# A change to a kernel

A Trainium2 kernel in raw Bass. Each change is traced through the code before it is run; then its result is given, and at the end why.

## The inputs

From the reference program:

~~~python
D_MODEL = 1024
BATCH = 1
SEQ = 512
DEPTH = 2
GRID_W = 64
CTX_LEN = 256
EPS = 1e-6
F32 = jnp.float32
HEAD_DIM = 64
GROUP_W = D_MODEL // 2
D_FF = 256 * ((8 * D_MODEL // 3 + 255) // 256)
N_MOD = 9
NA_HEADS = GROUP_W // HEAD_DIM
NA_WIN_R = 8
NA_WIN_C = 16
NA_QBLK = 16
NA_STRIP = NA_QBLK + NA_WIN_C
SSD_HEADS = GROUP_W // HEAD_DIM
SSD_P = HEAD_DIM
SSD_GROUPS = 2
SSD_STATE = 128
SSD_CONV = 4
SSD_CHUNK = 128
SSD_CONV_CH = GROUP_W + 2 * SSD_GROUPS * SSD_STATE
LRU_W = GROUP_W
LRU_BLOCKS = LRU_W // HEAD_DIM
LRU_BS = LRU_W // LRU_BLOCKS
LRU_CONV = 4
LRU_C = 8.0
DIFF_HEADS = GROUP_W // (2 * HEAD_DIM)
DIFF_QBLK = 128
ROPE_BASE = 10000.0
AB_SPLITS = (GROUP_W, GROUP_W, GROUP_W, GROUP_W, SSD_CONV_CH, 2 * SSD_HEADS)
AB_IN = sum(AB_SPLITS)
CD_SPLITS = (LRU_W, LRU_W, GROUP_W, GROUP_W, GROUP_W)
CD_IN = sum(CD_SPLITS)
kernel_name = 'hybrid_na_ssd_rglru_diffattn_prefix_dit'
~~~

The reference program's inputs, by name, type and shape:

~~~text
x: float32 [1, 512, 1024]
c: float32 [1, 1024]
ctx: float32 [1, 256, 1024]
c_ctx: float32 [1024]
w_mod: float32 [2, 1024, 9216]
b_mod: float32 [2, 9216]
norm_g: float32 [2, 3, 1024]
ffn_w1: float32 [2, 2, 1024, 2816]
ffn_w3: float32 [2, 2, 1024, 2816]
ffn_w2: float32 [2, 2, 2816, 1024]
ab_w_in: float32 [1, 1024, 3088]
ab_w_out: float32 [1, 1024, 1024]
na_q_g: float32 [1, 64]
na_k_g: float32 [1, 64]
na_rpb: float32 [1, 8, 15, 31]
ssd_conv_w: float32 [1, 4, 1024]
ssd_conv_b: float32 [1, 1024]
ssd_dt_bias: float32 [1, 2, 8]
ssd_a_log: float32 [1, 2, 8]
ssd_d: float32 [1, 8]
ssd_norm_g: float32 [1, 512]
cd_w_in: float32 [1, 1024, 2560]
cd_w_out: float32 [1, 1024, 1024]
lru_conv_w: float32 [1, 4, 512]
lru_conv_b: float32 [1, 512]
lru_wa: float32 [1, 2, 8, 64, 64]
lru_ba: float32 [1, 2, 512]
lru_wx: float32 [1, 2, 8, 64, 64]
lru_bx: float32 [1, 2, 512]
lru_lambda: float32 [1, 2, 512]
diff_q_g: float32 [1, 64]
diff_k_g: float32 [1, 64]
diff_lambda: float32 [1, 4, 64]
diff_subln_g: float32 [1, 128]
~~~

## The kernel

This version passes the check below. Parts that the changes do not touch are left out, as marked.

~~~python
from contextlib import ExitStack
import numpy as np
import concourse.bass as bass
import concourse.mybir as mybir
from concourse.alu_op_type import AluOpType as ALU
F32 = mybir.dt.float32
F32R = mybir.dt.float32r
ACT = mybir.ActivationFunctionType
AX = mybir.AxisListType
P = 128
D = 1024
NLAT, NCTX = 512, 256
# ... lines 13 to 58 left out
def build(nc, dr, upto=99):
    ctx = ExitStack()
    with ctx:
# ... lines 62 to 135 left out
        SET = (TB, SQ)
        sL = [[at(f"sL{s}{d}", [P, 512], SET[s] + 512 * d) for d in range(2)] for s in range(2)]
        sE = [[at(f"sE{s}{d}", [P, 512], SET[s] + 1024 + 512 * d) for d in range(2)] for s in range(2)]
# ... lines 139 to 177 left out
        G = [ctx.enter_context(nc.psum_tensor(f"G{s}", [P, 1024], F32)) for s in range(2)]
# ... lines 179 to 181 left out
        def sem(name):
            return ctx.enter_context(nc.semaphore(name))
# ... lines 184 to 225 left out
        r_mm, d_ready, l_ready, e_ready, m_ready, xdt_ready, y_mm, y_read, gz_done = (
            sem(n) for n in ("r_mm", "d_ready", "l_ready", "e_ready", "m_ready", "xdt_ready", "y_mm", "y_read", "gz_done"))
# ... lines 228 to 335 left out
        def _(pe):
# ... lines 337 to 340 left out
            def gemm_step(slot, k, nk, rh, rl, segs):
                W, L = wh[slot][:, k * P:(k + 1) * P], wl[slot][:, k * P:(k + 1) * P]
                for a, b, _s in segs:
                    pe.matmul(G[slot][:, a:b], W, rh[:, k, a:b], start=(k == 0), stop=False)
                for a, b, _s in segs:
                    pe.matmul(G[slot][:, a:b], W, rl[:, k, a:b], start=False, stop=False)
                for a, b, _s in segs:
                    mm = pe.matmul(G[slot][:, a:b], L, rh[:, k, a:b], start=False, stop=(k == nk - 1))
# ... lines 349 to 421 left out
            def na_pe():
# ... lines 423 to 436 left out
                def scores(u):
                    h, bank = u % 8, G[0][:, 512 * (u % 2):512 * (u % 2) + 512]
# ... lines 439 to 455 left out
                def turn(u):
# ... lines 457 to 459 left out
                    for c in range(4):
                        mm = pe.transpose(G[1][:, 512 * (u % 2) + P * c:512 * (u % 2) + P * c + P],
# ... lines 462 to 468 left out
                        pe.wait_ge(o_read, u - 1)
                    for c in range(4):
                        if u < 32:
                            g, w_, first, last = (2 * (u // 8) + c if c < 2 else 6 + c), 0, c == 0, c == 3
                        else:
                            g, w_, first, last = 8 + c % 2, c // 2, c % 2 == 0, c % 2 == 1
                        mm = pe.matmul(o[:, 64 * w_:64 * w_ + 64], nsT[u % 2][:, P * c:P * c + P],
                                       vtile(g)[:, 64 * h:64 * h + 64], start=first, stop=last)
                    mm.then_inc(pv_done, 1)
                def turn_out(gi):
                    pe.wait_ge(o_read, min(8 * gi + 8, NU))
                    if gi >= 2:
                        pe.wait_ge(na_cat, gi - 1)
                    else:
                        pe.wait_ge(vs_ready, 10)
                    for c in range(4):
                        mm = pe.transpose((B6, B7)[gi % 2][:, P * c:P * c + P], onorm[gi % 2][:, P * c:P * c + P],
                                          cst("ident"))
                    mm.then_inc(ot_done, 1)
                pe.wait_ge(kq_done, 8)
                for it in range(NU + 4):
                    if it < NU:
                        scores(it)
                    if it < 4:
                        pe.wait_ge(vs_ready, 10)
                        for _q in range(2):
                            pe.matmul(B7[:, 0:384], cst("ident"), con[:, 0:384], start=True, stop=True)
                    if 0 <= it - 2 < NU:
                        turn(it - 2)
                    if 0 <= it - 3 < NU:
                        values(it - 3)
                    if it >= 12 and (it - 12) % 8 == 0 and (it - 12) // 8 < 4:
                        turn_out((it - 12) // 8)
                turn_out(4)
                turn_out(5)
            def ssd_pe():
                pe.wait_ge(cv_ready, 8)
                for q in range(9):
                    if q < 2:
                        pe.wait_ge(na_cat, 5 + q)
                    else:
                        pe.wait_ge(tk_ready, q - 1)
                    for c in range(4):
                        tt = q if q < 6 else 2 * (q - 6) + c // 2
                        src = cv[:, c if q < 6 else 4 + c % 2, P * tt:P * tt + P]
                        mm = pe.transpose((B6, B7)[q % 2][:, P * c:P * c + P], src, cst("ident"))
                    mm.then_inc(tk_done, 1)
                pe.wait_ge(dt_set, 1)
                pe.wait_ge(o_read, NU)
                aout = NP[:, 0:96].rearrange("p (t c) -> p t c", c=16)
                pe.matmul(aout[:, :, 0:8], cst("trif"), dA[:, :, 0:8], start=True, stop=True)
                pe.matmul(aout[:, :, 8:16], cst("trib"), dA[:, :, 8:16], start=True, stop=True)
                pe.matmul(NP[:, 512:608], cst("ones"), dA[:].rearrange("p t c -> p (t c)"), start=True, stop=True
                          ).then_inc(acs_mm, 1)
                pe.wait_ge(tk_ready, 9)
                pe.wait_ge(pt_ready, NU)
                for s in range(5):
                    for d in range(2):
                        e = 2 * s + d
                        tt = (FWD_SEQ, BWD_SEQ)[d][s]
                        pe.wait_ge(xw_ready, e + 1)
                        if s:
                            pe.wait_ge(h_set, e - 1)
                        for g in range(2):
                            mm = pe.matmul(G[1][:, 512 * d + 256 * g:512 * d + 256 * g + 256],
                                           bst[:, tt, P * g:P * g + P], xw[e % 2][:, 256 * g:256 * g + 256],
                                           start=True, stop=True)
                        mm.then_inc(st_mm, 1)
                def prep_y(u):
                    tt, g, st = u // 2, u % 2, u % 2
                    if u < 2:
                        if u == 0:
                            pe.wait_ge(tk_ready, 9)
                            pe.wait_ge(p_ready, NU)
# ... lines 543 to 549 stand in the diff
                    for d in range(2):
                        for hh_ in range(4):
                            col = 8 * d + 4 * g + hh_
                            mm = pe.matmul(G[st][:, 512 * d + P * hh_:512 * d + P * hh_ + P],
                                           dA[:, tt, col:col + 1].to_broadcast([P, P]), cst(("trif", "trib")[d]),
                                           start=True, stop=True)
                    mm.then_inc(r_mm, 1)
                def y(u):
                    tt, g, st = u // 2, u % 2, u % 2
                    pe.wait_ge(m_ready, 2 * (u + 1))
                    pe.wait_ge(xdt_ready, 4 * (u + 1))
                    if u == 0:
                        pe.wait_ge(tm_set, 1)
                        pe.wait_ge(dend_set, 2)
                        pe.wait_ge(h_set, 10)
                    if g == 0 and tt >= 2:
                        pe.wait_ge(y_read, tt - 1)
                    for hh_ in range(4):
                        h = 4 * g + hh_
                        o = NP[64 * (h % 2):64 * (h % 2) + 64, 512 * (tt % 2) + P * (h // 2):512 * (tt % 2) + P * (h // 2) + P]
                        terms = [(xdt[st][d][:, 64 * hh_:64 * hh_ + 64], sL[st][d]) for d in range(2)]
                        for d in range(2):
                            pos = (FWD_SEQ, BWD_SEQ)[d].index(tt)
                            if pos:
                                terms.append((hst[d][pos - 1][:, 64 * h:64 * h + 64], sE[st][d]))
                        for q, (lh, rh_) in enumerate(terms):
                            mm = pe.matmul(o, lh, rh_[:, P * hh_:P * hh_ + P], start=(q == 0), stop=(q == len(terms) - 1))
                    mm.then_inc(y_mm, 1)
                prep_y(0)
                for u in range(12):
                    if u + 1 < 12:
                        prep_y(u + 1)
                    y(u)
                pe.wait_ge(y_read, 6)
                for c in range(4):
                    pe.wait_ge(gsq_done, c + 1)
                    for a, e, _s in SEGS:
                        mm = pe.matmul(NP[:, a:e], cst("ones"), sqg[c % 2][:, a:e], start=(c == 0), stop=(c == 3))
                    mm.then_inc(gn_sum, 1)
            def ab_out_pe():
                def ready(k):
                    if k == 0:
# ... lines 592 to 598 stand in the diff
            def ab_pe():
                norm(1, SEGS)
                ab_in_pe()
                na_pe()
                ssd_pe()
                ab_out_pe()
            def cd_in_pe():
                for c in range(CD_IN_T):
                    if c == 0:
                        gemm_pair(CD, xh, xl, SEGS, lambda k: pe.wait_ge(xn_ready, 32 + k + 1))
                    if c >= 2:
                        gemm(CD + c, c % 2, (CD + c) // 2, KC, xh, xl, LSEG if 8 <= c < 12 or c >= 16 else SEGS)
                    if 4 <= c < 7:
                        for tt in (2 * c - 8, 2 * c - 7):
                            if tt >= 2:
                                pe.wait_ge(v2_ready, tt - 1)
                            if tt == 0:
                                for s in range(2):
                                    pe.wait_ge(psum_free[s], (CD + 4) // 2)
                            for q in range(4):
                                mm = pe.transpose((B6, B7)[tt % 2][:, P * q:P * q + P], vT2[:, q, P * tt:P * tt + P],
                                                  cst("ident"))
                            mm.then_inc(v2_done, 1)
                    i = c - 5
                    if 0 <= i < 8:
                        pe.wait_ge(kq_sq, 8 + i + 1)
                        pe.wait_ge(kq_ln, 8 + i)
                        for a, e, _s in (SEGS if i < 4 else LSEG):
                            mm = pe.matmul(NP[:, a:e], cst("blk"), sq[i % 2][:, a:e], start=True, stop=True)
                        mm.then_inc(kq_sum, 1)
                    i = c - 7
                    if 0 <= i < 8:
                        pe.wait_ge(kq_done, 8 + i + 1)
                        if i < 2:
                            pe.wait_ge(v2_ready, 6)
                        else:
                            pe.wait_ge(t2_set, i - 1)
                        src = k2[:, i, 0:NLAT] if i < 4 else q2[:, i - 4, :]
                        pe.matmul((B6, B7)[i % 2], cst("swap"), src, start=True, stop=True).then_inc(rope_mm, 1)
            def cd_mid_pe():
                for s in range(2):
                    pe.wait_ge(psum_free[s], CDO // 2)
                pe.wait_ge(lruw_landed, 16)
                pe.wait_ge(rope_done, 8)
                def gates(p_):
                    if p_:
                        pe.wait_ge(p2_ready, 8 * p_)
                    else:
                        pe.wait_ge(cv_ready, 12)
                    for d in range(2):
                        for g in range(2):
                            if d:
                                pe.wait_ge(gate_sig, 4 * p_ + 1 + g)
                            for a, e, _s in SEGS:
                                mm = pe.matmul(G[g][:, a:e], lruw[:, 8 * g + 4 * d + p_, :], xc[:, p_, a:e],
                                               start=True, stop=True)
                            mm.then_inc(gate_mm, 1)
                def scores(a):
                    qt, h = a // 4, a % 4
                    for s in range(2):
                        if a % 4 == 0:
                            pe.wait_ge(gate_sig, 4 * (a // 4) + 3 + s)
                        else:
                            pe.wait_ge(p2_ready, 2 * a + s - 1)
                        hp = slice(64 * s, 64 * s + 64)
                        for b_, e, _s in SEGS:
                            mm = pe.matmul(G[s][:, b_:e], q2[hp, h, P * qt:P * qt + P], k2[hp, h, b_:e], start=True, stop=True)
                        mm.then_inc(s2_done, 1)
                def turn(a):
                    pe.wait_ge(w_done, a + 1)
                    if a:
                        pe.wait_ge(wt_ready, a)
                    for k in range(NT):
                        mm = pe.transpose(NP[:, P * k:P * k + P], wb[a % 2][:, P * k:P * k + P], cst("ident"))
# ... lines 673 to 713 left out
            for j in PE_MINI:
# ... lines 715 to 718 left out
                for k in range(KC):
                    mm = pe.matmul(G[0][:, 2 * j:2 * j + 2], mini[j][:, k * P:(k + 1) * P], sc[:, k, :],
# ... lines 721 to 740 left out
        def _(act):
# ... lines 742 to 762 left out
            def up(b, hb, look, mods, ns):
                def pair(i, nk, mods=None, more=False):
# ... lines 765 to 768 left out
                    act.activation(g1s[:, 0:ns], G[0][:, 0:ns], ACT.Silu).then_inc(psum_free[0], 1)
# ... lines 770 to 802 left out
            def norm(n, ns):
# ... lines 804 to 807 left out
                act.activation(rstd[:, 0:ns], sq[0][:, 0:ns], ACT.Exp, scale=-0.5).then_inc(rstd_ready, 1)
# ... lines 809 to 819 left out
            def ab_in_act():
                def rs(i):
# ... lines 822 to 828 left out
                    act.activation(rstd[:], ssq[:], ACT.Exp, scale=-0.5).then_inc(kq_rs, 1)
                def silu_conv(i):
                    act.wait_ge(conv_done, i + 1)
                    for a, e, o in ((0, NLAT, 0), (NLAT, T, 3)):
                        ins = act.activation(cv[:, i, a:e], cb[i % 2][:, a + o:e + o], ACT.Silu,
                                             bias=pr("scb")[:, i:i + 1])
                    ins.then_inc(cv_ready, 1)
                for c in range(AB_IN_T):
                    t, s = AB + c, c % 2
                    split_hi(t + 2, s, (t + 2) // 2, KC)
                    if c == 3:
                        act.wait_ge(wdt_landed, 16)
                        act.activation(wdh[:], wdt[:], ACT.Copy).then_inc(wdt_hi, 1)
                        act.activation(ea[:, 0, :], pr("alog"), ACT.Exp).then_inc(dt_exp, 1)
                    if 4 <= c < 12:
                        i = c - 4
                        act.wait_ge(psum_free[s], t // 2 + 1)
                        if i >= 2:
                            act.wait_ge(kq_sum, i - 1)
                        act.activation(sq[i % 2][:], kq[:, i, :], ACT.Square).then_inc(kq_sq, 1)
                        if i:
                            rs(i - 1)
                    if c == 12:
                        rs(7)
                        act.wait_ge(pad_zero, 1)
                    if 12 <= c < 20:
                        i = c - 12
                        act.wait_ge(mm_done, t + 1)
                        if i >= 2:
                            act.wait_ge(conv_done, i - 1)
                        act.activation(pad[i % 2][:, 2:2 + NLAT], G[s][:, 0:NLAT], ACT.Copy)
                        act.activation(pad[i % 2][:, 517:517 + NCTX], G[s][:, NLAT:T], ACT.Copy).then_inc(psum_free[s], 1)
                        if i:
                            silu_conv(i - 1)
                    if c == 14:
                        act.wait_ge(dt_abs, 1)
                        act.activation(dte[:], dtu[:], ACT.Exp, scale=-1.0).then_inc(dt_exp, 1)
                    if c == 20:
                        silu_conv(7)
                    if c >= 20:
                        act.wait_ge(mm_done, t + 1)
                        act.activation(zs[:, c - 20, :], G[s][:, 0:T], ACT.Silu).then_inc(psum_free[s], 1)
            def na_act():
                for g in range(10):
                    act.wait_ge(vt_done, g + 1)
                    act.activation(vtile(g), (B6, B7)[g % 2], ACT.Copy).then_inc(vs_ready, 1)
                def expo(u):
                    act.wait_ge(nmax_ready, u + 1)
                    if u >= 2:
                        act.wait_ge(tr_done, u - 1)
                    st = nst[:, u % 4, :]
                    if u < 32:
                        act.activation(nsP[u % 2][:], nsS[u % 2][:], ACT.Exp, bias=st[:, 0:1], accum_out=st[:, 2:3]
                                       ).then_inc(p_ready, 1)
                    else:
                        for w_ in range(2):
                            r = slice(256 * w_, 256 * w_ + 256)
                            ins = act.activation(nsP[u % 2][:, r], G[0][:, 512 * (u % 2) + 256 * w_:512 * (u % 2) + 256 * w_ + 256],
                                                 ACT.Exp, bias=st[:, w_:w_ + 1], accum_out=st[:, 2 + w_:3 + w_])
                        ins.then_inc(p_ready, 1)
                def copy_pt(u):
                    act.wait_ge(tr_done, u + 1)
                    if u >= 2:
                        act.wait_ge(pv_done, u - 1)
                    act.activation(nsT[u % 2][:], G[1][:, 512 * (u % 2):512 * (u % 2) + 512], ACT.Copy).then_inc(pt_ready, 1)
                def out_hi(gi):
                    act.wait_ge(ot_done, gi + 1)
                    src = (B6, B7)[gi % 2].rearrange("p (c t) -> p c t", c=4)
                    act.activation(cat_view(xh, gi), src if gi >= 4 else src.rearrange("p c (r w) -> p c r w", w=16),
                                   ACT.Copy).then_inc(cat_hi, 1)
                for it in range(NU + 4):
                    if it < NU:
                        expo(it)
                    if 0 <= it - 2 < NU:
                        copy_pt(it - 2)
                    if it >= 13 and (it - 13) % 8 == 0 and (it - 13) // 8 < 4:
                        out_hi((it - 13) // 8)
                out_hi(4)
                out_hi(5)
            def ssd_act():
                for q in range(9):
                    act.wait_ge(tk_done, q + 1)
                    dst = xst[:, q, :] if q < 6 else bst[:, 2 * (q - 6):2 * (q - 6) + 2, :].rearrange("p t c -> p (t c)")
                    act.activation(dst, (B6, B7)[q % 2], ACT.Copy).then_inc(tk_ready, 1)
                act.wait_ge(tm_set, 1)
                act.activation(dend[:], tm[:], ACT.Exp).then_inc(dend_set, 1)
# ... lines 915 to 928 stand in the diff
                    if c >= 2:
                        act.wait_ge(gn_sum, c - 1)
                    act.activation(sqg[c % 2][:], gy[:, c, :], ACT.Square).then_inc(gsq_done, 1)
                act.wait_ge(gn_sum, 4)
                act.activation(lng[:], NP[:, 0:T], ACT.Ln, bias=eps[:, 0:1], scale=1.0 / 512).then_inc(gn_ln, 1)
                act.wait_ge(gn_ln, 1)
                act.activation(rsg[:], lng[:], ACT.Exp, scale=-0.5).then_inc(gn_rs, 1)
                for c in range(4):
                    act.wait_ge(vg_ready, c + 1)
                    act.activation(xh[:, 4 + c, :], vg[c % 2][:], ACT.Copy).then_inc(gcat_hi, 1)
            def cd_in_act():
                def rs(i):
                    ns = T if i < 4 else NLAT
                    act.wait_ge(kq_sum, 8 + i + 1)
                    act.wait_ge(kq_rs, 8 + i)
                    act.activation(ssq[:, 0:ns], NP[:, 0:ns], ACT.Ln, bias=eps[:, 0:1], scale=1.0 / HD).then_inc(kq_ln, 1)
                    act.wait_ge(kq_ln, 8 + i + 1)
                    act.wait_ge(kq_done, 8 + i)
                    act.activation(rstd[:, 0:ns], ssq[:, 0:ns], ACT.Exp, scale=-0.5).then_inc(kq_rs, 1)
                def add_bias(i):
                    act.wait_ge(conv_done, 8 + i + 1)
                    for a, e, o in ((0, NLAT, 0), (NLAT, T, 3)):
                        ins = act.activation(xc[:, i, a:e], cb[i % 2][:, a + o:e + o], ACT.Identity,
                                             bias=pr("lcb")[:, i:i + 1])
                    ins.then_inc(cv_ready, 1)
                for c in range(CD_IN_T):
                    t, s = CD + c, c % 2
                    split_hi(t + 2, s, (t + 2) // 2, KC)
                    if c == 2:
                        act.wait_ge(dl_set, 1)
                        act.activation(coef[:, 1, :], coef[:, 0, :], ACT.Exp, scale=-1.0).then_inc(coef_exp, 1)
                        act.wait_ge(dl_set, 3)
                        act.activation(dl[:, 2:4], dl[:, 0:2], ACT.Exp).then_inc(dl_exp, 1)
                    if 4 <= c < 7:
                        for tt in (2 * c - 8, 2 * c - 7):
                            act.wait_ge(v2_done, tt + 1)
                            act.activation(vtok[:, tt, :], (B6, B7)[tt % 2], ACT.Copy).then_inc(v2_ready, 1)
                    if 4 <= c < 12:
                        i = c - 4
                        act.wait_ge(psum_free[s], t // 2 + 1)
                        if i >= 2:
                            act.wait_ge(kq_sum, 8 + i - 1)
                        if i < 4:
                            act.activation(sq[i % 2][:], k2[:, i, :], ACT.Square).then_inc(kq_sq, 1)
                        else:
                            act.activation(sq[i % 2][:, 0:NLAT], q2[:, i - 4, :], ACT.Square).then_inc(kq_sq, 1)
                        if i:
                            rs(i - 1)
                    if c == 12:
                        rs(7)
                        act.wait_ge(pad_zero, 2)
                    if 12 <= c < 16:
                        i = c - 12
                        act.wait_ge(mm_done, t + 1)
                        if i >= 2:
                            act.wait_ge(conv_done, 8 + i - 1)
                        act.activation(pad[i % 2][:, 2:2 + NLAT], G[s][:, 0:NLAT], ACT.Copy)
                        act.activation(pad[i % 2][:, 517:517 + NCTX], G[s][:, NLAT:T], ACT.Copy).then_inc(psum_free[s], 1)
                        if i:
                            add_bias(i - 1)
                    if c == 16:
                        add_bias(3)
                    if c >= 16:
                        act.wait_ge(mm_done, t + 1)
                        act.activation(gate[:, c - 16, :], G[s][:, 0:NLAT], ACT.Gelu_apprx_tanh).then_inc(psum_free[s], 1)
            def cd_mid_act():
                act.wait_ge(coef_set, 1)
                def gates(p_):
                    for d in range(2):
                        for g, (dst, bias) in enumerate(((lR, "lba"), (lI, "lbx"))):
                            act.wait_ge(gate_mm, 4 * p_ + 2 * d + g + 1)
                            if p_:
                                act.wait_ge(lru_h, p_)
                            act.activation(dst[d][:], G[g][:, 0:T], ACT.Sigmoid, bias=pr(bias)[:, 4 * d + p_:4 * d + p_ + 1]
                                           ).then_inc(gate_sig, 1)
                def decay(p_):
                    for d in range(2):
                        e = 4 * d + p_
                        act.wait_ge(gate_sig, 4 * p_ + 2 * d + 1)
                        act.activation(lA[d][:], lR[d][:], ACT.Exp, scale=coef[:, 6, e:e + 1]).then_inc(lru_a, 1)
# ... lines 1009 to 1017 left out
                def att(a):
                    if a < NA2:
                        for s in range(2):
# ... lines 1021 to 1023 left out
                            act.activation(pb[a % 2][s][:], G[s][:, 0:T], ACT.Exp, bias=st2[:, a % 4, s:s + 1],
# ... lines 1025 to 1051 left out
                act.activation(hrs[:], hsq[:, 1, :], ACT.Exp, scale=-0.5).then_inc(rr_ready, 1)
# ... lines 1053 to 1091 left out
        def _(dve):
            chained = [0]
            def chain(ins):
                chained[0] += 1
                ins.then_inc(dve_chain, 1)
# ... lines 1097 to 1118 left out
            def up(b, hb, look, mods, ns):
                def pair(i, nk):
# ... lines 1121 to 1127 left out
                    dve.tensor_tensor(hf[:, 0:ns], g1s[:, 0:ns], G[1][:, 0:ns], ALU.mult).then_inc(psum_free[1], 1)
# ... lines 1129 to 1141 left out
            def down(d, look, same, n, segs):
                for i in range(DOWN // 2):
                    for s in range(2):
                        t = d + 2 * i + s
                        dve.wait_ge(mm_done, t + 1)
                        for a, b, c in segs:
                            j = 2 * i + s
                            ins = dve.scalar_tensor_tensor(x[:, j, a:b], G[s][:, a:b], modG[:, n, j, c:c + 1],
                                                           x[:, j, a:b], ALU.mult, ALU.add)
                        ins.then_inc(psum_free[s], 1)
# ... lines 1152 to 1184 left out
            def norm(n, segs):
# ... lines 1186 to 1193 left out
                for j in range(KC):
# ... lines 1195 to 1198 left out
                    for a, b, c in segs:
                        ins = dve.tensor_scalar(yn[j % 2][:, a:b], vn[j % 2][:, a:b], modA[:, n, j, c:c + 1],
                                                M[:, c0 + j, c:c + 1], ALU.mult, ALU.add)
                    ins.then_inc(aff_done, 1)
# ... lines 1203 to 1219 left out
            def ab_in_dve():
# ... lines 1221 to 1227 left out
                def conv(i):
# ... lines 1229 to 1233 left out
                    for k in range(4):
                        tap = pr("scw")[:, 4 * i + k:4 * i + k + 1]
                        if k == 0:
                            ins = dve.tensor_scalar(dst[:], src[:, 0:771], tap, None, ALU.mult)
                        else:
                            ins = dve.scalar_tensor_tensor(dst[:], src[:, k:k + 771], tap, dst[:], ALU.mult, ALU.add)
                        if k < 3:
                            ins.then_inc(conv_tap, 1)
                            dve.wait_ge(conv_tap, 3 * i + k + 1)
                    ins.then_inc(conv_done, 1)
                for c in range(AB_IN_T):
                    t, s = AB + c, c % 2
                    if c < 12:
                        dve.wait_ge(mm_done, t + 1)
                        dst = vT[:, c, :] if c < 4 else kq[:, c - 4, :]
                        if c < 8:
                            dve.tensor_copy(dst, G[s][:, 0:T]).then_inc(psum_free[s], 1)
                        else:
                            dve.tensor_copy(dst[:, 0:NLAT].rearrange("p (n r c) -> p n r c", n=4, c=16),
                                            G[s][:, 0:NLAT].rearrange("p (r n c) -> p n r c", n=4, c=16))
                            dve.tensor_copy(dst[:, NLAT:T], G[s][:, NLAT:T]).then_inc(psum_free[s], 1)
# ... lines 1255 to 1258 left out
                    if c == 4:
                        dve.wait_ge(qg_set, 2)
                        for s_ in range(2):
                            ins = dve.memset(pad[s_][:], 0.0)
                        ins.then_inc(pad_zero, 1)
# ... lines 1264 to 1283 left out
            def na_dve():
# ... lines 1285 to 1294 left out
                def biased_max(u):
                    dve.wait_ge(s_done, u + 1)
                    st, bank = nst[:, u % 4, :], G[0][:, 512 * (u % 2):512 * (u % 2) + 512]
                    if u == 0:
                        dve.wait_ge(vs_ready, 10)
                    if u < 32:
# ... lines 1301 to 1305 left out
                        dve.tensor_reduce(st[:, 0:1], nsS[u % 2][:], AX.X, ALU.max, negate=True).then_inc(nmax_ready, 1)
                    else:
                        dve.tensor_reduce(st[:, 0:2], bank.rearrange("p (w k) -> p w k", w=2), AX.X, ALU.max, negate=True
                                          ).then_inc(nmax_ready, 1)
                def scale_out(u):
                    h, st = u % 8, nst[:, u % 4, :]
                    nw = 1 if u < 32 else 2
                    dve.wait_ge(p_ready, u + 1)
                    dve.reciprocal(st[:, 4:4 + nw], st[:, 2:2 + nw]).then_inc(inv_ready, 1)
# ... lines 1315 to 1318 left out
                    for w_ in range(nw):
                        o = NP[:, 512 * (u % 2) + 64 * w_:512 * (u % 2) + 64 * w_ + 64]
                        ins = dve.tensor_scalar(onorm[(u // 8 + w_) % 2][:, 64 * h:64 * h + 64], o, st[:, 4 + w_:5 + w_], None,
                                                ALU.mult)
                    ins.then_inc(o_read, 1)
                def out_lo(gi):
                    dve.wait_ge(cat_hi, gi + 1)
                    src = (B6, B7)[gi % 2].rearrange("p (c t) -> p c t", c=4)
                    if gi < 4:
                        for c in range(4):
                            ins = dve.tensor_tensor(cat_view(xl, gi)[:, c], src[:, c].rearrange("p (r w) -> p r w", w=16),
                                                    cat_view(xh, gi)[:, c].bitcast(F32), ALU.subtract)
                    else:
                        ins = dve.tensor_tensor(cat_view(xl, gi), src, cat_view(xh, gi).bitcast(F32), ALU.subtract)
                    ins.then_inc(na_cat, 1)
# ... lines 1334 to 1342 left out
            def ssd_dve():
# ... lines 1344 to 1350 left out
                for s in range(5):
                    for d in range(2):
# ... lines 1353 to 1363 left out
                        bank = G[1][:, 512 * d:512 * d + 512]
# ... lines 1365 to 1368 left out
                def decays(u):
                    tt, g, st = u // 2, u % 2, u % 2
                    dve.wait_ge(r_mm, u + 1)
                    if u >= 2:
                        dve.wait_ge(y_mm, u - 1)
                    for d in range(2):
                        dve.tensor_tensor(cbm[st][d][:], (B6, B7)[st][:, 0:P], cst(("trif", "trib")[d]), ALU.mult
                                          ).then_inc(cb_set, 1)
                    for d in range(2):
                        for hh_ in range(4):
                            col = 8 * d + 4 * g + hh_
                            r = slice(P * hh_, P * hh_ + P)
                            dve.tensor_scalar(sL[st][d][:, r], G[st][:, 512 * d + P * hh_:512 * d + P * hh_ + P],
                                              acs[:, tt, col:col + 1], 0.0, ALU.subtract, ALU.min).then_inc(d_ready, 1)
                def weights(u):
                    tt, g, st = u // 2, u % 2, u % 2
                    v3 = lambda ap: ap.rearrange("p (h i) -> p h i", h=4)
                    dve.wait_ge(cb_set, 2 * (u + 1))
                    for d in range(2):
                        dve.wait_ge(l_ready, 2 * u + d + 1)
                        dve.tensor_tensor(v3(sL[st][d][:]), v3(sL[st][d][:]),
                                          cbm[st][d][:].unsqueeze(1).to_broadcast([P, 4, P]), ALU.mult).then_inc(m_ready, 1)
                def read_y(tt):
                    dve.wait_ge(y_mm, 2 * tt + 2)
                    for c in range(4):
                        ins = dve.scalar_tensor_tensor(gy[:, c, P * tt:P * tt + P], cv[:, c, P * tt:P * tt + P],
# ... lines 1395 to 1397 left out
                    ins.then_inc(y_read, 1)
# ... lines 1399 to 1416 left out
            def cd_in_dve():
# ... lines 1418 to 1441 left out
                def conv(i):
# ... lines 1443 to 1447 left out
                    for k in range(4):
                        tap = pr("lcw")[:, 4 * i + k:4 * i + k + 1]
                        if k == 0:
                            ins = dve.tensor_scalar(dst[:], src[:, 0:771], tap, None, ALU.mult)
                        else:
                            ins = dve.scalar_tensor_tensor(dst[:], src[:, k:k + 771], tap, dst[:], ALU.mult, ALU.add)
                        if k < 3:
                            ins.then_inc(conv_tap, 1)
                            dve.wait_ge(conv_tap, 24 + 3 * i + k + 1)
                    ins.then_inc(conv_done, 1)
                for c in range(CD_IN_T):
                    t, s = CD + c, c % 2
                    if c < 12:
                        dve.wait_ge(mm_done, t + 1)
                        if c < 8:
                            dve.tensor_copy(vT2[:, c, :] if c < 4 else k2[:, c - 4, :], G[s][:, 0:T]).then_inc(psum_free[s], 1)
                        else:
                            dve.tensor_copy(q2[:, c - 8, :], G[s][:, 0:NLAT]).then_inc(psum_free[s], 1)
# ... lines 1466 to 1476 left out
                    if c == 4:
                        for s_ in range(2):
                            ins = dve.memset(pad[s_][:], 0.0)
                        ins.then_inc(pad_zero, 1)
# ... lines 1481 to 1486 left out
            def cd_mid_dve():
# ... lines 1488 to 1519 left out
                def att(a):
# ... lines 1521 to 1525 left out
                    if a < NA2:
                        for s in range(2):
                            dve.wait_ge(s2_done, 2 * a + s + 1)
                            dve.tensor_reduce(st2[:, a % 4, s:s + 1], G[s][:, 0:T], AX.X, ALU.max, negate=True
                                              ).then_inc(max2_ready, 1)
                    if 1 <= a <= NA2:
                        b = a - 1
                        st = st2[:, b % 4, :]
# ... lines 1534 to 1536 left out
                        dve.reciprocal(st[:, 4:6], st[:, 2:4]).then_inc(inv_ready, 1)
                        dve.wait_ge(inv_ready, NU + 2 * b + 1)
                        dve.scalar_tensor_tensor(st[:, 6:7], st[:, 5:6], dl[:, 5:6], st[:, 2:3], ALU.mult, ALU.mult
# ... lines 1540 to 1543 left out
                        dve.scalar_tensor_tensor(wb[b % 2][:], pb[b % 2][1][:], st[:, 6:7], pb[b % 2][0][:], ALU.mult, ALU.add
# ... lines 1545 to 1586 left out
            pairs = G[0][:, 0:4 * KC].rearrange("p (t s) -> p t s", s=2)
# ... lines 1588 to 1601 left out
                down(ABO, KC if upto >= 2 else 0, KC, 1, SEGS)
            if upto >= 2:
                prep(2, 20)
                norm(2, SEGS)
                ffn(1, 2, BASE["ffn1"], KC, 20, SEGS)
                prep(3, 40)
                norm(3, SEGS)
                ffn(2, 3, BASE["ffn2"], KC if upto >= 3 else 0, None, SEGS)
            if upto >= 3:
                prep(4, 40)
                norm(4, SEGS)
                cd_in_dve()
                cd_mid_dve()
                down(CDO, KC, KC, 4, LSEG)
                prep(5, 40)
                norm(5, LSEG)
                ffn(3, 5, BASE["ffn3"], 0, None, LSEG)
        @block.gpsimd
        def _(pool):
            def add_squares(n, ns):
                for j in range(KC - 1):
                    pool.wait_ge(sq_done, 8 * n + j + 1)
                    if j == 0:
                        pool.tensor_copy(ssq[:, 0:ns], sq[0][:, 0:ns]).then_inc(ssq_acc, 1)
                    else:
                        pool.wait_ge(ssq_acc, 7 * n + j)
                        pool.tensor_tensor(ssq[:, 0:ns], ssq[:, 0:ns], sq[j % 2][:, 0:ns], ALU.add
                                           ).then_inc(ssq_acc, 1)
            def norm(n, ns):
                add_squares(n, ns)
                pool.wait_ge(rstd_ready, n + 1)
                for j in range(1, KC):
                    if j >= 2:
                        pool.wait_ge(aff_done, 8 * n + j - 1)
                    pool.tensor_tensor(vn[j % 2][:, 0:ns], x[:, j, 0:ns], rstd[:, 0:ns], ALU.mult
                                       ).then_inc(v_ready, 1)
            def prod_mods(it0):
                with pool.Fori(0, FH - 1) as i:
                    for j in range(3):
                        pool.wait_ge(mod_dot, i * 3 + (3 * it0 + j + 1))
                        pool.tensor_tensor(mraw[:, j, :], mraw[:, j, :], scb[:, 1, :], ALU.mult).then_inc(mod_prod, 1)
            def ab_pool():
                pool.wait_ge(rb_landed, 16 * ROWS)
                pool.wait_ge(mask_landed, 16)
                pool.wait_ge(bm_zero, 2)
                for u in range(32):
                    n, h = u // 8, u % 8
                    if u >= 2:
                        pool.wait_ge(na_biased, u - 1)
                    row = rb[:, h, 16 - STRIP_OFF[n]:48 - STRIP_OFF[n]]
                    win = bass.AP(tensor=row.tensor, offset=row.offset, ap=[row.ap[0], [RPB_ROW, ROWS], [1, 32]])
                    pool.tensor_tensor(bm[u % 2][:, 0:256].rearrange("p (r c) -> p r c", c=32), win,
                                       namask[:, (0, 1, 1, 2)[n], :].rearrange("p (r c) -> p r c", c=32), ALU.add
                                       ).then_inc(bm_ready, 1)
                pool.wait_ge(dw_set, 1)
                pool.wait_ge(tk_ready, 9)
                for e in range(10):
                    d, tt = e % 2, (FWD_SEQ, BWD_SEQ)[e % 2][e // 2]
                    if e >= 2:
                        pool.wait_ge(st_mm, e - 1)
                    pool.tensor_tensor(xw[e % 2][:].rearrange("p (h q) -> p h q", q=64),
                                       xst[:, tt, :].rearrange("p (h q) -> p h q", q=64),
                                       heads(dend[:, tt, 8 * d:8 * d + 8], 8, 64), ALU.mult).then_inc(xw_ready, 1)
                def gate(tt):
                    pool.wait_ge(y_read, tt + 1)
                    tk = slice(P * tt, P * tt + P)
                    pool.tensor_tensor(gy[:, :, tk], gy[:, :, tk], zs[:, :, tk], ALU.mult).then_inc(gz_done, 1)
                for u in range(12):
                    tt, g, st = u // 2, u % 2, u % 2
                    if u == 0:
                        pool.wait_ge(na_cat, 6)
                    if u >= 2:
                        pool.wait_ge(y_mm, u - 1)
                    for d in range(2):
                        pool.tensor_tensor(xdt[st][d][:].rearrange("p (h q) -> p h q", q=64),
# ... lines 1677 to 1684 stand in the diff
                    if g == 1 and tt >= 1:
                        gate(tt - 1)
                gate(5)
            def cd_pool():
                pool.wait_ge(rope_landed, 16)
                for i in range(8):
                    pool.wait_ge(kq_done, 8 + i + 1)
                    pool.wait_ge(dl_set, 3)
                    if i >= 2:
                        pool.wait_ge(rope_done, i - 1)
                    src = k2[:, i, 0:NLAT] if i < 4 else q2[:, i - 4, :]
                    pool.tensor_tensor(t1b[i % 2][:], src, rope[:, 0, :], ALU.mult).then_inc(t1_ready, 1)
                for p_ in range(4):
                    for d in range(2):
                        pool.wait_ge(gate_sig, 4 * p_ + 2 * d + 2)
                        pool.tensor_tensor(lI[d][:], lI[d][:], xc[:, p_, :], ALU.mult).then_inc(lru_ix, 1)
                    for d in range(2):
                        pool.wait_ge(lru_a, 2 * p_ + d + 1)
                        pool.tensor_tensor(lX[d][:], lA[d][:], lA[d][:], ALU.mult).then_inc(lru_a2, 1)
                    for d in range(2):
                        pool.wait_ge(lru_q, 2 * p_ + d + 1)
                        pool.wait_ge(lru_ix, 2 * p_ + d + 1)
                        pool.tensor_tensor(lI[d][:], lI[d][:], lR[d][:], ALU.mult).then_inc(lru_b, 1)
            norm(0, T)
            prod_mods(0)
            prod_mods(10)
            if upto >= 1:
                norm(1, T)
                ab_pool()
            if upto >= 2:
                norm(2, T)
                prod_mods(20)
                prod_mods(30)
                norm(3, T)
            if upto >= 3:
                norm(4, T)
                cd_pool()
                norm(5, NLAT)
def host_arrays(a):
    f = np.float32
    def tiles(w_, cols=None):
        k, n = w_.shape
        return np.ascontiguousarray(w_.reshape(k // P, P, n // P, P).transpose(2, 1, 0, 3)).reshape(n // P, P, k)
    def vec(v):
        return np.asarray(v).reshape(-1, P).T
    out = {}
    xt = np.concatenate([a["x"][0], a["ctx"][0]], axis=0).T
    out["x"] = np.ascontiguousarray(xt.reshape(KC, P, T).transpose(1, 0, 2))
    out["wmn"] = np.stack([a["w_mod"][i].T.reshape(NMT, P, D) for i in range(2)]).reshape(2 * NMT, P, D)
    out["wmk"] = tiles(a["w_mod"][0][:, 0:16 * P])[list(PE_MINI)]
    out["ccb"] = np.broadcast_to(np.stack([a["c"][0], a["c_ctx"]])[None], (P, 2, D))
    w13, w2 = [], []
    for i in range(2):
        for h in range(2):
            t1, t3 = tiles(a["ffn_w1"][i, h]), tiles(a["ffn_w3"][i, h])
            w13.append(np.stack([t1, t3], 1).reshape(2 * FC, P, D))
            for q in range(2):
                w2.append(tiles(a["ffn_w2"][i, h][q * FH * P:(q + 1) * FH * P]))
    out["w13"], out["w2"] = np.concatenate(w13), np.concatenate(w2)
    abw, gw = a["ab_w_in"][0], 512
    order = [(2 * gw, 3 * gw), (gw, 2 * gw), (0, gw), (4 * gw, 6 * gw), (3 * gw, 4 * gw)]
    out["abin"] = np.concatenate([tiles(abw[:, p:q]) for p, q in order])
    out["wdt"] = np.ascontiguousarray(abw[:, 6 * gw:].reshape(KC, P, 16).transpose(1, 0, 2)).reshape(P, KC * 16)
    out["about"] = tiles(a["ab_w_out"][0])
    cdw = a["cd_w_in"][0]
    order = [(4 * gw, 5 * gw), (3 * gw, 4 * gw), (2 * gw, 3 * gw), (gw, 2 * gw), (0, gw)]
    out["cdin"] = np.concatenate([tiles(cdw[:, p:q]) for p, q in order])
    out["cdout"] = tiles(a["cd_w_out"][0])
    bd = np.zeros((2, 2, 4, P, P), f)
    for g, n in enumerate(("lru_wa", "lru_wx")):
        for b in range(2):
            bd[g, :, :, 64 * b:64 * b + 64, 64 * b:64 * b + 64] = a[n][0].reshape(2, 4, 2, 64, 64)[:, :, b]
    out["lruw"] = np.ascontiguousarray(bd.reshape(16, P, P).transpose(1, 0, 2)).reshape(P, 16 * P)
    table = np.zeros(RPB_LEN + 16, f)
# ... lines 1759 to 1811 left out
~~~

## The check

Each version is built for the chip and then run in the instruction-level simulator with its race detector on. The run must end, and the outputs must be finite and agree with the reference within bounds. A version can fail by a data race, a semaphore race, a deadlock, NaN or inf, wrong values, a read of memory that it has not written, or a refusal by the build. The simulator fills memory that was never written with NaN and refuses most reads of bytes that still belong to an earlier tile. The race detector takes semaphore waits and drains, with what follows from them, as order. Queue order serves between TensorE's matmuls and transposes, except in the row-tile case below; on another engine it does not order a compute instruction's write after an earlier compute instruction's read, whatever the distance. It also counts as data races, when nothing orders them, two engines on one PSUM bank and 32-partition quadrant, reads included; two matmuls from different row tiles of one tiling mode into one bank and quadrant; and two Pool instructions in which different Q7 cores both read or both write the same 16 partitions, the cores being counted from each operand's start partition. A wait on an engine's compute instruction covers its earlier compute instructions. Most reads of SBUF or PSUM bytes last written under another tensor's name are refused, padding included.

## Change 1, to the kernel above

~~~diff
--- before.py
+++ after.py
@@ -543,7 +543,7 @@
                         else:
                             pe.wait_ge(h_set, 10)
                     else:
-                        pe.wait_ge(e_ready, u - 1)
+                        pe.wait_ge(e_ready, 2 * (u - 1))
                         pe.wait_ge(cb_set, 2 * (u - 1))
                     tk = slice(P * tt, P * tt + P)
                     pe.matmul((B6, B7)[st][:, 0:P], cv[:, 4 + g, tk], cv[:, 6 + g, tk], start=True, stop=True)
@@ -592,7 +592,7 @@
                         pe.wait_ge(na_cat, 6)
                     if k >= 4:
                         pe.wait_ge(ssd_cat, k - 3)
-                pe.wait_ge(e_ready, 12)
+                pe.wait_ge(e_ready, 24)
                 gemm_pair(ABO, xh, xl, SEGS, ready)
                 for c in range(2, AB_OUT_T):
                     gemm(ABO + c, c % 2, (ABO + c) // 2, KC, xh, xl, SEGS)
@@ -915,14 +915,13 @@
                 act.activation(cdec[:].rearrange("p t c -> p (t c)"), NP[:, 512:608], ACT.Exp).then_inc(dend_set, 1)
                 for u in range(12):
                     st = u % 2
-                    act.wait_ge(d_ready, 8 * (u + 1))
-                    for d in range(2):
-                        act.activation(sL[st][d][:], sL[st][d][:], ACT.Exp).then_inc(l_ready, 1)
                     if u >= 2:
                         act.wait_ge(y_mm, u - 1)
                     for d in range(2):
-                        ins = act.activation(sE[st][d][:], G[st][:, 512 * d:512 * d + 512], ACT.Exp)
-                    ins.then_inc(e_ready, 1)
+                        act.wait_ge(d_ready, 8 * u + 4 * (d + 1))
+                        act.activation(sE[st][d][:], G[st][:, 512 * d:512 * d + 512], ACT.Exp).then_inc(e_ready, 1)
+                    for d in range(2):
+                        act.activation(sL[st][d][:], sL[st][d][:], ACT.Exp).then_inc(l_ready, 1)
                 for c in range(4):
                     if c == 0:
                         act.wait_ge(gz_done, 6)
@@ -1677,8 +1676,8 @@
                                            xst[:, tt, 256 * g:256 * g + 256].rearrange("p (h q) -> p h q", q=64),
                                            heads(dt[:, tt, 8 * d + 4 * g:8 * d + 4 * g + 4], 4, 64), ALU.mult
                                            ).then_inc(xdt_ready, 1)
-                    pool.wait_ge(e_ready, u + 1)
                     for d in range(2):
+                        pool.wait_ge(e_ready, 2 * u + d + 1)
                         v = sE[st][d][:].rearrange("p (h i) -> p h i", h=4)
                         pool.tensor_tensor(v, v, cv[:, 6 + g, P * tt:P * tt + P].unsqueeze(1).to_broadcast([P, 4, P]), ALU.mult
                                            ).then_inc(xdt_ready, 1)
~~~

### Trace

1. The hunks in order.
- `prep_y`, u >= 2: the `e_ready` wait goes from u - 1 to 2 * (u - 1). It guards G[st] (two PSUM banks) and B6/B7[st].
- `ab_out_pe`: the `e_ready` wait goes from 12 to 24, before `gemm_pair` writes G.
- `ssd_act`: the sE exponentials move ahead of the sL ones. `d_ready` is waited per direction, `e_ready` rises once per direction, and the `y_mm` wait now precedes the sL exponentials.
- `ab_pool`: `e_ready, u + 1` becomes `2 * u + d + 1` inside the d loop.

2. Counts of `e_ready`. Unit u raises it to 2u+1 after sE[st][0] and 2u+2 after sE[st][1], all from ACT. After u=0 it is 2, after u=5 it is 12, after u=11 it is 24. `prep_y(2)` waits for 2, which is unit 0 complete. `prep_y(7)` waits for 12, unit 5 complete. `prep_y(11)` waits for 20, unit 9 complete. Each is the previous user of the same G[st]. The final wait of 24 is reachable and is the last increment. Only one engine increments, so no different increments can meet these waits.

3. Can ACT read a PSUM bank while DVE reads it? The Trainium skill's PSUM page counts two reading engines on one bank and quadrant as a collision. `decays(u)` issues four reads of G[st][:, 0:512] and then four of G[st][:, 512:1024], each with `.then_inc(d_ready, 1)`. Before unit u the count is 8u. ACT's wait for d=0 is 8u+4: 4 at u=0, 44 at u=5, 92 at u=11. All DVE reads of the first bank are then complete, and DVE is at most on the second. For d=1 the wait is 8u+8, which ends the reads of the second bank. A row of G is 1024 fp32 values, so 512 columns are exactly one 2 KiB bank. DVE's next unit uses the other G. Its return to this G requires `r_mm, u + 3`, which PE raises only after `prep_y(u + 2)` waited `e_ready` at 2(u+1). The suspicion closes on `act.wait_ge(d_ready, 8 * u + 4 * (d + 1))`.

4. Can PE overwrite G under a read? `prep_y(u)` needs both sE reads of u-2, and the second followed `d_ready` 8(u-1), so all DVE reads ended too. B6/B7[st] keeps its own `cb_set, 2 * (u - 1)` wait. PE's writes into both banks precede the single `mm.then_inc(r_mm, 1)`, so ACT with four `d_ready` increments still sees bank 1 fully written, because DVE waited `r_mm, u + 1` before all eight.

5. sL: does the exponential still follow every write? The sL loop comes after the d=1 iteration of the sE loop, which waited 8(u+1). All eight slices of sL[st] are written. `l_ready` still rises to 2u+1 and 2u+2, matching `2 * u + d + 1` in `weights`.

6. Does anyone rely on `e_ready` to cover the sL exponentials, which now follow it? PE's `y(u)` reads sL after `m_ready, 2 * (u + 1)`, and each `m_ready` follows `l_ready`. DVE's rewrite of sL in `decays(u + 2)` waits `y_mm, u + 1`, hence y(u). Pool writes sE and xdt only. For the end, PE has passed y(11), with `m_ready` 24 and so `l_ready` 24, before `ab_out_pe`. Nothing printed loses its order.

7. sE: old readers and earlier owners. ACT waits `y_mm, u - 1`, which is y(u-2), the last reader of sE[st]; y(u-2) itself waited Pool's four `xdt_ready`. At u=2 that is `y_mm` 1; at u=11 it is 10. For u=0, sE[0][0] starts at TB+1024, while DVE's remaining writes go to sL[0][1] at TB+512 onward, 512 elements long by the spacing, so they are disjoint. DVE waits for nothing between its fourth and eighth slice, so `d_ready` 4 carries the same foreign order as 8 did.

8. Pool: is d=0 multiplied too early? At u=0 it waits 1 then 2, at u=5 11 then 12, at u=11 23 then 24. Each covers exactly the sE[st][d] used. The in-place product touches only that buffer while ACT writes the other.

9. A cycle? ACT's `y_mm, u - 1` now precedes sL(u), but `decays(u)` already waits the same value before producing `d_ready`, so no dependency is added. y(u-2) needs `l_ready` and `e_ready` of u-2, finished in an earlier ACT trip. PE's `prep_y(u + 1)` ahead of y(u) needs `e_ready` 2u, from ACT trip u-1, which needs only y(u-3). The order of `decays` and `weights` in the DVE driver is in lines left out; with `decays(u)` already needing y(u-2), no printed edge is lengthened into a loop.

10. Weighing. No fault is found. The riskiest new access is ACT's read of bank 0 of G[st] beside DVE's reads of bank 1, closed by the per-direction `d_ready` wait at a bank boundary. Remaining doubt lies in unprinted lines that might use `e_ready`. The forecast is a pass.

Verdict before the run: it passes the check (chance of passing: 92 in 100).

### Result

The version passed the check.

## Why change 1 passed

A near version failed with a data race:

~~~text
PsumBankConflict: PSUM bank conflict (core 0): Activation READ(G0) and the earlier DVE READ(G0) both use PSUM bank 0, partitions 0-31, and nothing orders them: the earlier instruction is DVE instruction #632 and engine Activation is only synchronized with DVE instructions through #622.
[cut]
~~~

From that version to this one:

~~~diff
--- before.py
+++ after.py
@@ -544,6 +544,5 @@
                             pe.wait_ge(h_set, 10)
                     else:
-                        pe.wait_ge(e_ready, u - 1)
-                        pe.wait_ge(d_ready, 8 * (u - 1))
+                        pe.wait_ge(e_ready, 2 * (u - 1))
                         pe.wait_ge(cb_set, 2 * (u - 1))
                     tk = slice(P * tt, P * tt + P)
@@ -594,6 +593,5 @@
                     if k >= 4:
                         pe.wait_ge(ssd_cat, k - 3)
-                pe.wait_ge(e_ready, 12)
-                pe.wait_ge(d_ready, 96)
+                pe.wait_ge(e_ready, 24)
                 gemm_pair(ABO, xh, xl, SEGS, ready)
                 for c in range(2, AB_OUT_T):
@@ -918,11 +916,9 @@
                 for u in range(12):
                     st = u % 2
-                    act.wait_ge(r_mm, u + 1)
                     if u >= 2:
                         act.wait_ge(y_mm, u - 1)
                     for d in range(2):
-                        ins = act.activation(sE[st][d][:], G[st][:, 512 * d:512 * d + 512], ACT.Exp)
-                    ins.then_inc(e_ready, 1)
-                    act.wait_ge(d_ready, 8 * (u + 1))
+                        act.wait_ge(d_ready, 8 * u + 4 * (d + 1))
+                        act.activation(sE[st][d][:], G[st][:, 512 * d:512 * d + 512], ACT.Exp).then_inc(e_ready, 1)
                     for d in range(2):
                         act.activation(sL[st][d][:], sL[st][d][:], ACT.Exp).then_inc(l_ready, 1)
@@ -1681,6 +1677,6 @@
                                            heads(dt[:, tt, 8 * d + 4 * g:8 * d + 4 * g + 4], 4, 64), ALU.mult
                                            ).then_inc(xdt_ready, 1)
-                    pool.wait_ge(e_ready, u + 1)
                     for d in range(2):
+                        pool.wait_ge(e_ready, 2 * u + d + 1)
                         v = sE[st][d][:].rearrange("p (h i) -> p h i", h=4)
                         pool.tensor_tensor(v, v, cv[:, 6 + g, P * tt:P * tt + P].unsqueeze(1).to_broadcast([P, 4, P]), ALU.mult
~~~

The easiest place to break was ACT's read of `G[st]` for sE while DVE's `decays` still reads the same tensor. The check, as stated and as the PSUM page says, counts two engines on one bank and quadrant as a conflict, reads included.

DVE raises `d_ready` once per slice: four for columns 0 to 511, then four for 512 to 1023. Each half is one 2 KiB bank. `act.wait_ge(d_ready, 8 * u + 4 * (d + 1))` lets ACT into the first bank only after its four DVE reads and into the second only after all eight. ACT may then overlap DVE only in different banks.

Before its sE reads the near version waited only `act.wait_ge(r_mm, u + 1)`, which orders ACT after PE's writes, and from u = 2 on `y_mm, u - 1`, which covers y(u-2) and no read of `decays(u)`. It put `d_ready, 8 * (u + 1)` after both sE reads. Its message names ACT and DVE reads of G0 in bank 0, with ACT synchronized through DVE #622 and the conflicting read at #632. The message does not name the trip or slice; it is likely an even unit, since only those use G0 in this loop.

The near version also had PE's own `d_ready` waits. Here `e_ready` 2(u - 1), and 24 at the end, cover them, because each unit's second sE read follows its eighth `d_ready`.

The trace in hindsight. The forecast was right. Step 3 decided it, with step 4 carrying the order on to PE's next writes.

Step 6, "Pool writes sE and xdt only": inside the same loop `gate(tt - 1)` also writes `gy`.

Step 8, "touches only that buffer": the product also reads `cv[:, 6 + g, ...]`, which this loop does not write.

Step 9, "which needs only y(u-3)": ACT trip u-1 also waits `d_ready` up to 8u, hence `decays(u-1)` and `r_mm` u. That adds no cycle by the printed waits.

Step 9 left the order of `decays` and `weights` open, in left-out lines. The pass settles that no deadlock arises, and that no unprinted use of `e_ready` trips the checker. Behaviour on a chip is not run.

To carry over. When one engine starts reading a PSUM tensor while another is still reading it, check that each wait count falls on a bank boundary, and that any wait dropped downstream is implied by the increment that replaces it.
